# A change to a kernel

A Trainium2 kernel in raw Bass. Each change is traced through the code before it is run; then its result is given, and at the end why.

## The inputs

From the reference program:

~~~python
D_MODEL = 1024
BATCH = 1
SEQ = 1024
DEPTH = 2
HEAD_DIM = 64
N_MIXERS = 4
HEADS_PER_MIXER = D_MODEL // (N_MIXERS * HEAD_DIM)
GROUP_WIDTH = HEADS_PER_MIXER * HEAD_DIM
MIX_WIDTH = N_MIXERS * GROUP_WIDTH
BLOCK = 128
NORM_EPS = 1e-6
MLA_Q_RANK = 192
MLA_KV_RANK = 128
MLA_NOPE = 32
MLA_ROPE = 32
MLA_V = HEAD_DIM
ROPE_BASE = 10000.0
DILATED_PAIRS = ((128, 1), (512, 4), (2048, 16))
DIL_ALIGN = BLOCK * 16
SWA_WINDOW = 128
SWA_KV_HEADS = 2
SWA_GROUP = HEADS_PER_MIXER // SWA_KV_HEADS
N_GROUPS = 4
EXPERTS_PER_GROUP = 8
N_EXPERTS = N_GROUPS * EXPERTS_PER_GROUP
TOP_K = 2
D_EXPERT = 256
EXPERT_BLOCK = 128
IN_SPLITS = (MLA_Q_RANK, MLA_KV_RANK, MLA_ROPE, 3 * GROUP_WIDTH, 3 * GROUP_WIDTH, HEADS_PER_MIXER, GROUP_WIDTH, 2 * SWA_KV_HEADS * HEAD_DIM)
IN_WIDTH = sum(IN_SPLITS)
kernel_name = 'hybrid_headgroup_mla_dilated_fox_swa_hmoe'
_drawn_inputs = setup_inputs
def setup_inputs(seed: int = 0) -> dict:
    key = jax.random.key(seed)
    ks = jax.random.split(key, 20)
    def nrm(k, shape, scale):
        return jax.random.normal(k, shape, jnp.float32) * scale
    def gain(k, shape):
        return 1.0 + 0.02 * jax.random.normal(k, shape, jnp.float32)
    H = HEADS_PER_MIXER
    return {
        'x': nrm(ks[0], (BATCH, SEQ, D_MODEL), 1.0),
        'norm1_g': gain(ks[1], (DEPTH, D_MODEL)),
        'w_in': nrm(ks[2], (DEPTH, D_MODEL, IN_WIDTH), D_MODEL ** -0.5),
        'mla_gcq': gain(ks[3], (DEPTH, MLA_Q_RANK)),
        'mla_gckv': gain(ks[4], (DEPTH, MLA_KV_RANK)),
        'mla_wuq': nrm(ks[5], (DEPTH, MLA_Q_RANK, H * (MLA_NOPE + MLA_ROPE)), MLA_Q_RANK ** -0.5),
        'mla_wukv': nrm(ks[6], (DEPTH, MLA_KV_RANK, H * (MLA_NOPE + MLA_V)), MLA_KV_RANK ** -0.5),
        'qk_gq': gain(ks[7], (DEPTH, N_MIXERS, HEAD_DIM)),
        'qk_gk': gain(ks[8], (DEPTH, N_MIXERS, HEAD_DIM)),
        'fox_bf': 2.0 + 0.5 * jax.random.normal(ks[9], (DEPTH, H), jnp.float32),
        'sink': nrm(ks[10], (DEPTH, H), 0.5),
        'w_o': nrm(ks[11], (DEPTH, MIX_WIDTH, D_MODEL), 0.5 * MIX_WIDTH ** -0.5),
        'norm2_g': gain(ks[12], (DEPTH, D_MODEL)),
        'w_rg': nrm(ks[13], (DEPTH, D_MODEL, N_GROUPS), D_MODEL ** -0.5),
        'b_rg': nrm(ks[14], (DEPTH, N_GROUPS), 0.01),
        'w_re': nrm(ks[15], (DEPTH, D_MODEL, N_EXPERTS), D_MODEL ** -0.5),
        'b_re': nrm(ks[16], (DEPTH, N_EXPERTS), 0.01),
        'w1': nrm(ks[17], (DEPTH, N_EXPERTS, D_MODEL, D_EXPERT), D_MODEL ** -0.5),
        'w3': nrm(ks[18], (DEPTH, N_EXPERTS, D_MODEL, D_EXPERT), D_MODEL ** -0.5),
        'w2': nrm(ks[19], (DEPTH, N_EXPERTS, D_EXPERT, D_MODEL), D_EXPERT ** -0.5),
    }
def setup_inputs(seed=0):
    import zlib
    import numpy as np
    out = dict(_drawn_inputs(seed))
    spreads = {}
    factors = {'norm1_g': 2.763,
     'mla_gcq': 6.918,
     'mla_gckv': 5.742,
     'qk_gq': 3.596,
     'qk_gk': 4.575,
     'sink': 8.0}
    for name, (base, spread) in spreads.items():
        noise = np.random.default_rng([zlib.crc32(name.encode()), seed]).standard_normal(out[name].shape)
        drawn = base * np.exp(spread * noise) if base else spread * noise
        out[name] = jnp.asarray(drawn.astype(out[name].dtype))
    for name, factor in factors.items():
        out[name] = (out[name] * factor).astype(out[name].dtype)
    return out
~~~

## The kernel

This version passes the check below. Parts that the changes do not touch are left out, as marked.

~~~python
import itertools
from contextlib import ExitStack
import concourse.bass as bass
from concourse import mybir
ALU = mybir.AluOpType
ACT = mybir.ActivationFunctionType
AX = mybir.AxisListType
F32 = mybir.dt.float32
I32 = mybir.dt.int32
U32 = mybir.dt.uint32
P = 128
EPS = 1e-6
NEG = -1e30
HD = 64
HEADS = 4
MIXERS = 4
NQR, NKV, NROPE, NNOPE = 192, 128, 32, 32
GW = HEADS * HD
# ... lines 19 to 21 left out
AUG = HD + 2
EARLY = (8, 3, 2 * HEADS * HD, 2 * MIXERS, HEADS, HEADS)
# ... lines 24 to 26 left out
        self.sem, self.per_pass = sem, per_pass
    def at(self, done, k):
        return done * self.per_pass + k
def trunk(nc, ins, consts, scratch, out):
    x_in = ins["x"]
    _, SEQ, D = x_in.shape
    L = ins["w_o"].shape[0]
    NT = SEQ // P
# ... lines 35 to 48 left out
    with ctx:
# ... lines 50 to 59 left out
        ident, ones, upto, before = (fixed[:, n * P:(n + 1) * P] for n in range(4))
        iota = fixed[:, 4 * P:5 * P]
        after = itertools.accumulate((5 * P, NT * NROPE, 1, 2 * NT, 1, 1))
# ... lines 63 to 69 left out
        gain_a = gain_a.rearrange("p (h c) -> p h c", c=HD)
# ... lines 71 to 74 left out
        ssq = sb("ssq", [P, NT, 30])
        rs = sb("rs", [P, NT, 30])
        eif, rr, rel, gates = (ssq[:, :, :].rearrange("p t n -> p (t n)")[:, 2 * NT * a:2 * NT * (a + 1)].rearrange(
            "p (t k) -> p t k", k=2) for a in range(4))
        fg = sb("fg", [P, NT, HEADS])
        fox = sb("fox", [P, 3, NT, HEADS])
        cum = sb("cum", [P, NT, HEADS])
# ... lines 82 to 88 left out
        s.NT = NT
# ... lines 90 to 133 left out
        s.before = before
        s.consts = consts
        s.cos_sin = cos_sin
        s.cum = cum
        s.eps = eps
        s.fg = fg
        s.fox = fox
        s.gain_qk = gain_qk
        s.gates = gates
        s.ident = ident
# ... lines 144 to 155 left out
        s.rs = rs
        s.rx = rx
        s.ssq = ssq
# ... lines 159 to 164 left out
        s.den_dram, s.cum_dram = scratch["den"], scratch["cum"]
# ... lines 166 to 178 left out
        for layer in range(L):
# ... lines 180 to 201 left out
def load_w_in(sp, s, g, layer, chunks=range(len(CHUNKS))):
# ... lines 203 to 208 left out
    NT = s.NT
# ... lines 210 to 241 left out
    half = s.NT // 2
# ... lines 243 to 254 left out
def project(nc, s, g, layer, block):
    P_, NT, KT = P, s.NT, s.KT
# ... lines 257 to 277 left out
    def blockfn(block):
        @block.sync
        def _(sp):
# ... lines 281 to 295 left out
            for t in range(NT):
# ... lines 297 to 305 left out
                elif t + 2 < NT:
# ... lines 307 to 311 left out
        def _(pe):
            def transpose_x(i, j):
                wait_x(pe, i, j)
                xs = x_t[j].rearrange("p (q k) -> p k q", k=KT)
                for k in range(KT):
                    mm = pe.transpose(bk[3 + k // 4][:, (k % 4) * P:(k % 4 + 1) * P], xs[:, k, :], s.ident[:, :])
                mm.then_inc(g.xT.sem, 1)
            def tile(i, j, last):
                t = 2 * i + j
                def chunk(c):
# ... lines 322 to 325 left out
                    elif t == 0:
# ... lines 327 to 346 left out
                for n, (a, b) in enumerate(((0, 128), (128, 192), (192, 320))):
                    mm = pe.transpose(bk[5][0:b - a, n * P:(n + 1) * P], lat[j][:, a:b], s.ident[:, :])
# ... lines 349 to 366 left out
        def _(act):
# ... lines 368 to 375 left out
            def head_roots(after, out, squares):
                act.wait_ge(g.red.sem, after)
                nc.scalar.activation(out, squares, ACT.Sqrt, scale=1.0 / HD,
                                     bias=s.eps[:, 0:1]).then_inc(g.hrt.sem, 1)
            def tile(i, j, last):
                t = 2 * i + j
                def evac(c):
# ... lines 383 to 388 left out
                    elif c < 3:
                        dst = pm[1][:, t, (c - 1) * 384:c * 384]
                    elif c < 5:
# ... lines 392 to 394 left out
                    if c == 4:
                        nc.scalar.activation(s.fg[:, t, :], bk[b][:, 384:388], ACT.Copy,
                                             scale=s.rx[:, j, 2:3]).then_inc(g.mo.sem, 1)
                    nc.scalar.activation(dst, bk[b][:, 0:(384 if c == 4 else CHUNKS[c])], ACT.Copy,
# ... lines 399 to 411 left out
                if t > 0:
                    head_roots(g.red.at(layer, t), s.rs[:, t - 1, :], s.ssq[:, t - 1, :])
                evac(2)
                evac(3)
                if last:
                    head_roots(g.red.at(layer, t + 1), s.rs[:, t, 8:16], s.ssq[:, t, 8:16])
# ... lines 418 to 421 left out
                for n in range(3):
                    q = 64 if n == 1 else P
                    nc.scalar.activation(latT[j][0:q, n, :], bk[5][0:q, n * P:(n + 1) * P], ACT.Copy,
# ... lines 425 to 427 left out
            nc.scalar.activation(s.junk[:, 1:2], s.eps[:, 0:1], ACT.Copy).then_inc(g.mo.sem, 3)
# ... lines 429 to 434 left out
            def last_head_roots():
                head_roots(g.red.at(layer, NT + 1), s.rs[:, NT - 1, 16:30], s.ssq[:, NT - 1, 16:30])
                head_roots(g.red.at(layer, NT + 2), s.rs[:, NT - 1, 0:8], s.ssq[:, NT - 1, 0:8])
            s.last_head_roots = last_head_roots
        @block.vector
        def _(dve):
# ... lines 441 to 467 left out
            def sum_squares(after, out, squares):
                dve.wait_ge(g.sq.sem, after)
                nc.vector.tensor_reduce(out, squares.rearrange("p (h c) -> p h c", c=HD), AX.X,
# ... lines 471 to 474 left out
            def tile(i, j, last):
# ... lines 476 to 480 left out
                if t > 0:
                    head_scales(g.hrt.at(layer, t), s.rs[:, t - 1, :])
                if last:
                    sum_squares(g.sq.at(layer, 4 * t + 1), s.ssq[:, t, 8:16], sqb[:, 512:1024])
# ... lines 485 to 487 left out
                kva = bk[7][:, 0:384].rearrange("p (h c) -> p h c", h=HEADS)
                ka = pa[:, GW:2 * GW].rearrange("p (h c) -> p h c", h=HEADS)
                if last:
                    head_scales(g.hrt.at(layer, NT), s.rs[:, t, 8:16])
# ... lines 492 to 499 left out
                nc.vector.tensor_scalar(pa[:, 2 * GW:3 * GW].rearrange("p (h c) -> p h c", h=HEADS),
                                        kva[:, :, NNOPE:NNOPE + HD], s.rl[:, j, 2, 1:2], None,
                                        ALU.mult).then_inc(g.ao.sem, 1)
                nc.vector.tensor_tensor(ka[:, :, NNOPE:HD],
                                        bcast(lat[j][:, 320:352].unsqueeze(1), [P, HEADS, NROPE]),
                                        bcast(s.ones[:, 0:NROPE].unsqueeze(1), [P, HEADS, NROPE]),
                                        ALU.mult).then_inc(g.ao.sem, 1)
                if not last:
                    sum_squares(g.sq.at(layer, 4 * t + 4), s.ssq[:, t, :], sqb)
# ... lines 509 to 518 left out
            nc.vector.tensor_scalar(s.gain_qk[:, 0:MIXERS], s.gain_raw[:, 0:MIXERS], -HD ** -0.5, None,
# ... lines 520 to 522 left out
            def last_sums():
                sum_squares(g.sq.at(layer, 4 * NT - 1), s.ssq[:, NT - 1, 16:30], sqb[:, 1024:1920])
                sum_squares(g.sq.at(layer, 4 * NT), s.ssq[:, NT - 1, 0:8], sqb[:, 0:512])
            def last_scales():
                head_scales(g.hrt.at(layer, NT + 1), s.rs[:, NT - 1, 16:30])
                head_scales(g.hrt.at(layer, NT + 2), s.rs[:, NT - 1, 0:8])
            s.last_sums, s.last_scales = last_sums, last_scales
        @block.gpsimd
        def _(pool):
# ... lines 532 to 537 left out
            def scale(t, m):
                n = 8 if m < 3 else 6
                heads = pm[m][:, t, 0:HD * n].rearrange("p (h c) -> p h c", c=HD)
                nc.gpsimd.tensor_tensor(heads, heads, bcast(s.rs[:, t, 8 * m:8 * m + n].unsqueeze(2), [P, n, HD]),
                                        ALU.mult).then_inc(g.sc.sem, 1)
            def rotate(t):
# ... lines 544 to 547 left out
                hv = qk.rearrange("p (h c) -> p h c", c=HD)
# ... lines 549 to 580 left out
PAIRS = MIXERS * HEADS // 2
# ... lines 582 to 584 left out
FOX_AT = 3
class Item:
    def __init__(self, m, qb, j, bank, at):
# ... lines 588 to 591 left out
        self.bank, self.at = bank, at
class Step:
    def __init__(self, i, pair, k, blocks, last):
        self.i, self.pair, self.k, self.last = i, pair, k, last
# ... lines 596 to 598 left out
        self.items, at = [], 0
        for n, qb in enumerate(blocks):
            for j in range(2):
                self.items.append(Item(self.m, qb, j, n, at))
                at += self.items[-1].nb
        self.count = at
        self.both = any(x.nk > 512 for x in self.items)
        self.slot = i % 3
        self.groups = [(g, min(4, at - g)) for g in range(0, at, 4)]
def plan_steps(nt):
    steps = []
    for pair in range(PAIRS):
        if pair // 2 == 3:
            blocks = [[qb, qb + 1] for qb in range(0, nt, 2)]
        else:
            blocks = [[qb, qb + 1] for qb in range(0, nt // 2, 2)] + [[qb] for qb in range(nt // 2, nt)]
        for k, b in enumerate(blocks):
            steps.append(Step(len(steps), pair, k, b, k == len(blocks) - 1))
    return steps
def plan_ring(steps):
    ring = [("qk", (0, q), "va"[q % 2]) for q in range(4)]
    for st in steps:
# ... lines 621 to 627 stand in the diff
    if st.k == 0 and st.pair > 0:
        out.append((st.pair - 1, 1))
    if st.k == 2:
        out.append((st.pair, 0))
    return out
def cum_at(st):
    return [(st.pair + 1, st.k)] if (st.pair + 1) // 2 == 2 and st.k < 2 else []
def heads_at(st):
    if st.pair + 1 == PAIRS:
        return []
    if st.window:
        return [(st.pair + 1, 2 * st.k + n) for n in range(2)] if st.k < 2 else []
    return [(st.pair + 1, st.k)] if st.k < 4 else []
def attend_signals(s):
    sig = s.counted
    NT = s.NT
    steps = plan_steps(NT)
    ring = plan_ring(steps)
    n = len(steps)
# ... lines 647 to 649 left out
    g.cd = sig("forget_tables_ready", HEADS)
# ... lines 651 to 659 left out
    g.tp = sig("ring_filled", len(ring))
    g.ra = sig("ring_emptied_scalar", sum(who == "a" for _, _, who in ring))
    g.rv = sig("ring_emptied_vector", sum(who == "v" for _, _, who in ring))
# ... lines 663 to 665 left out
    g.rd = sig("denominators_inverted", 2 * PAIRS)
    g.dw = sig("denominators_stored", 16 * 2 * PAIRS)
    g.dr = [sig(f"denominators_spread{j}", 32 * PAIRS) for j in range(2)]
    g.cw = sig("gate_sums_stored", 16)
    g.cu = [sig(f"gate_sums_spread{h}", 16) for h in range(HEADS)]
    g.on = sig("heads_out", 2 * PAIRS)
    g.nm = sig("heads_normalised", 2 * PAIRS)
    return g
def attend(nc, s, g, layer, block):
    NT, SEQ = s.NT, s.SEQ
    HALF = NT // 2
    bk, pm = s.banks, s.pm
    w = s.r_win
    steps = plan_steps(NT)
    ring = plan_ring(steps)
    ring_at = {(kind, key): n for n, (kind, key, _) in enumerate(ring)}
    def cut(at, n, count):
        return [w[:, at + j * n:at + (j + 1) * n] for j in range(count)]
    qT, kT = cut(2048, 1024, 2), cut(4096, 1024, 2)
    weights = cut(6144, 2048, 3)
    pT = cut(12288, 2048, 2)
    bias = cut(16384, 1024, 2)
    def spread_to(n):
# ... lines 689 to 694 stand in the diff
    causal = s.w_lat[:, 0:SEQ]
    mixT = s.r_tile[:, :].rearrange("p (t k n) -> p k t n", t=NT, k=8)
    s.w_o = s.r_proj[:, 0:8192].rearrange("p (k n) -> p k n", k=8)
    cum = s.cum[:, :, :]
    dilated = [cut(0, 1024, 2), bias]
    cum_keys = [cut(0, 1024, 2), [s.r_proj[:, 8192 + 1024 * j:9216 + 1024 * j] for j in range(2)]]
    cum_diag = [bias, [s.r_proj[:, 10240 + 1024 * j:11264 + 1024 * j] for j in range(2)]]
    gp = s.project_sems
    O = bk[7]
    def tab(st, x):
        if st.window:
            return bias[st.pair % 2][:, 2 * P * (x.j + 1) - x.nk:2 * P * (x.j + 1)]
        if st.m == 1:
            return dilated[st.pair % 2][x.j][:, SEQ - x.nk:SEQ]
        return causal[:, SEQ - x.nk:SEQ]
    def last_of(pair):
        return sum(st.pair <= pair for st in steps)
    def items_to(i):
        return sum(len(st.items) for st in steps[:i + 1])
    def step_of(pair, qb):
        return next(st for st in steps if st.pair == pair and qb in st.qbs)
    def emptied(n, who):
        return sum(w_ == who for _, _, w_ in ring[:n + 1])
    def wait_bank_empty(eng, n):
        who = ring[n][2]
        sem = g.ra if who == "a" else g.rv
        eng.wait_ge(sem.sem, sem.at(layer, emptied(n, who)))
    def ring_bank(kind, key):
        return bk[4 + ring_at[kind, key] % RING]
    def groups_done(i, who):
        n = ring_at["w", (i, len(steps[i].groups) - 1)]
        return emptied(n, who)
# ... lines 727 to 735 stand in the diff
        for j in range(2):
            sp.dma_start(spread_to(n)[HD * j:HD * (j + 1), :],
                         kept[j].rearrange("b q -> (b q)").partition_broadcast(HD)).then_inc(g.dr[n % 2].sem, 16)
    def normalise(pool, pair, half):
        n = 2 * pair + half
        mine = mixT[:, 2 * MIXER_OF[pair // 2] + pair % 2, HALF * half:HALF * (half + 1), :]
        pool.wait_ge(g.on.sem, g.on.at(layer, n + 1))
        pool.wait_ge(g.dr[n % 2].sem, g.dr[n % 2].at(layer, 32 * (n // 2 + 1)))
        nc.gpsimd.tensor_tensor(mine, mine, spread_to(n).rearrange("p (t n) -> p t n", n=P),
                                ALU.mult).then_inc(g.nm.sem, 1)
    s.spread_denominators, s.normalise = spread_denominators, normalise
    @block.sync
    def _(sp):
        sp.wait_ge(gp.mm.sem, gp.mm.at(layer, 6 * NT - 5))
        for h in range(2):
            sp.dma_start(dilated[0][h], s.consts["dilated"][h]).then_inc(g.dil[0].sem, 16)
        sp.wait_ge(gp.mm.sem, gp.mm.at(layer, 6 * NT))
        for h in range(2):
            sp.dma_start(dilated[1][h], s.consts["dilated"][2 + h]).then_inc(g.dil[1].sem, 16)
        sp.wait_ge(gp.am.sem, gp.am.at(layer, NT))
        sp.dma_start(causal, s.consts["causal"]).then_inc(g.causal.sem, 16)
        for st in steps:
            if st.k == 0 and st.pair == 2:
                sp.wait_ge(g.cw.sem, g.cw.at(layer, 16))
                sp.wait_ge(g.pv.sem, g.pv.at(layer, last_of(1)))
                for h in range(HEADS):
                    sp.dma_start(cum_keys[h // 2][h % 2].rearrange("p (t n) -> p t n", n=P),
                                 s.cum_dram[layer, :, h].partition_broadcast(P)).then_inc(g.cu[h].sem, 16)
            if st.k == 0 and st.pair == 4:
                sp.wait_ge(g.pv.sem, g.pv.at(layer, last_of(3)))
                sp.dma_start(s.w_o, s.ins["w_o"][layer].rearrange("(k p) n -> p k n", p=P)).then_inc(g.wo.sem, 16)
            if st.k == 0 and st.pair == 5:
                sp.wait_ge(g.mx.sem, g.mx.at(layer, items_to(last_of(4) - 1)))
                for x in range(2):
# ... lines 770 to 779 stand in the diff
    def _(pe):
        def take(kind, key):
            n = ring_at[kind, key]
            if n >= RING:
                wait_bank_empty(pe, n - RING)
            return bk[4 + n % RING]
        def transpose_heads(pair, q):
            a, half = q // 2, q % 2
            m, x = MIXER_OF[pair // 2], pair % 2
            pe.wait_ge(gp.sc.sem, gp.sc.at(layer, 4 * (NT - 1) + (4, 1, 2, 3)[m]))
            bank = take("qk", (pair, q))
            for t in range(4 * half, 4 * half + 4):
                if a == 0 or m < 3:
                    heads = pm[m][:, t, GW * a + P * x:GW * a + P * (x + 1)]
                    mm = pe.transpose(bank[:, t % 4 * P:(t % 4 + 1) * P], heads, s.ident[:, :])
                else:
                    for j in range(2):
                        mm = pe.matmul(bank[HD * j:HD * (j + 1), t % 4 * P:(t % 4 + 1) * P],
                                       pm[m][:, t, GW + HD * x:GW + HD * (x + 1)], s.ident[:, :],
                                       start=True, stop=True)
            mm.then_inc(g.tp.sem, 1)
        def sum_fox():
            bank = take("fox", 0)
            pe.wait_ge(g.fxd.sem, g.fxd.at(layer, 3))
            ls = s.fox[:, 1]
            pe.matmul(bank[:, 0:NT * HEADS], s.upto[:, :], ls.rearrange("p t h -> p (t h)"),
                      start=True, stop=False)
            for t in range(NT - 1):
                left = NT - 1 - t
                mm = pe.matmul(bank[:, (t + 1) * HEADS:NT * HEADS], s.ones[:, :],
# ... lines 810 to 815 stand in the diff
                pe.wait_ge(g.rv.sem, g.rv.at(layer, emptied(ring_at["qk", (st.pair, 3)], "v")))
                if st.i == 0:
                    pe.wait_ge(g.ra.sem, g.ra.at(layer, 2))
            if st.i > 0:
                pe.wait_ge(g.mx.sem, g.mx.at(layer, items_to(st.i - 1)))
            for n, qb in enumerate(st.qbs):
                two = st.items[2 * n:2 * n + 2]
                at, nk = two[0].kb0 * P, two[0].nk
                for c in range(0, nk, 512):
                    cw = min(512, nk - c)
                    for it in two:
                        rows = slice(HD * it.j, HD * (it.j + 1))
                        mm = pe.matmul(bk[2 * it.j + it.bank + c // 512][:, 0:cw],
                                       qT[x][rows, qb * P:(qb + 1) * P], kT[x][rows, at + c:at + c + cw],
                                       start=True, stop=True)
            mm.then_inc(g.lg.sem, 1)
        def transpose_weights(st, n):
            at, count = st.groups[n]
            ready = sum(it.at < at + count for it in st.items)
            pe.wait_ge(g.ex.sem, g.ex.at(layer, items_to(st.i - 1) + ready))
            bank = take("w", (st.i, n))
            for b in range(count):
                mm = pe.transpose(bank[:, b * P:(b + 1) * P],
                                  weights[st.slot][:, (at + b) * P:(at + b + 1) * P], s.ident[:, :])
            mm.then_inc(g.tp.sem, 1)
        def values(st):
            pe.wait_ge(g.ra.sem, g.ra.at(layer, groups_done(st.i, "a")))
            if len(st.groups) > 1:
                pe.wait_ge(g.rv.sem, g.rv.at(layer, groups_done(st.i, "v")))
            if st.qbs[0] % HALF == 0 and st.i > 0:
                pe.wait_ge(g.on.sem, g.on.at(layer, 2 * st.pair + st.qbs[0] // HALF))
            for n, qb in enumerate(st.qbs):
                two = st.items[2 * n:2 * n + 2]
                for b in range(two[0].nb):
                    for it in two:
                        h = 2 * (st.pair % 2) + it.j
                        v0 = 384 + HD * (st.pair % 2) if st.window else 2 * GW + HD * h
                        mm = pe.matmul(O[HD * it.j:HD * (it.j + 1), qb % HALF * P:(qb % HALF + 1) * P],
                                       pm[st.m][:, it.kb0 + b, v0:v0 + HD],
                                       pT[st.i % 2][:, (it.at + b) * P:(it.at + b + 1) * P],
                                       start=b == 0, stop=b == it.nb - 1)
            mm.then_inc(g.pv.sem, 1)
        pe.wait_ge(gp.mo.sem, gp.mo.at(layer, 7 * NT + 3))
        transpose_heads(0, 0)
        transpose_heads(0, 1)
        pe.wait_ge(gp.ao.sem, gp.ao.at(layer, 4 * NT + 1))
        transpose_heads(0, 2)
        transpose_heads(0, 3)
        for i in range(AHEAD):
            logits(steps[i])
        for st in steps:
            if st.i + AHEAD < len(steps):
                logits(steps[st.i + AHEAD])
            for n in range(len(st.groups)):
                transpose_weights(st, n)
            if st.i > 0:
# ... lines 872 to 880 stand in the diff
            h = 2 * (pair % 2) + j
            pool.wait_ge(g.cu[h].sem, g.cu[h].at(layer, 16))
            nc.gpsimd.tensor_tensor(cum_diag[pair % 2][j].rearrange("p (t n) -> p t n", n=P),
                                    cum_keys[pair % 2][j].rearrange("p (t n) -> p t n", n=P),
                                    bcast(causal[:, SEQ - P:SEQ].unsqueeze(1), [P, NT, P]),
                                    ALU.add).then_inc(g.cd.sem, 1)
        for st in steps:
            for pair, half in norm_at(st):
                if 2 * pair + half < 2 * PAIRS - 2:
                    normalise(pool, pair, half)
            for pair, j in cum_at(st):
                if pair == 4 and j == 0:
                    pool.wait_ge(g.causal.sem, g.causal.at(layer, 16))
                within_blocks(pair, j)
    @block.scalar
    def _(act):
        act.wait_ge(gp.gq.sem, gp.gq.at(layer, 1))
        for q in (1, 3):
            a, half = q // 2, q % 2
            act.wait_ge(g.tp.sem, g.tp.at(layer, q + 1))
            nc.scalar.activation((qT, kT)[a][0][:, 512 * half:512 * half + 512], ring_bank("qk", (0, q)), ACT.Copy,
                                 scale=s.gain_qk[:, MIXERS * a + MIXER_OF[0]:MIXERS * a + MIXER_OF[0] + 1]).then_inc(
                                     g.ra.sem, 1)
        def forget_gates():
            act.wait_ge(g.fxd.sem, g.fxd.at(layer, 1))
            nc.scalar.activation(s.fox[:, 1], s.fox[:, 0], ACT.Abs).then_inc(g.fxa.sem, 1)
            act.wait_ge(g.fxa.sem, g.fxa.at(layer, 1))
            nc.scalar.activation(s.fox[:, 1], s.fox[:, 1], ACT.Exp, scale=-1.0).then_inc(g.fxa.sem, 1)
            act.wait_ge(g.fxa.sem, g.fxa.at(layer, 2))
            nc.scalar.activation(s.fox[:, 2], s.fox[:, 1], ACT.Ln, bias=s.ones[:, 0:1]).then_inc(g.fxa.sem, 1)
# ... lines 911 to 915 left out
                else:
                    act.wait_ge(g.mx.sem, g.mx.at(layer, items_to(st.i - 1) + n + 1))
                p = weights[st.slot][:, it.at * P:(it.at + it.nb) * P]
                top = (floor if st.window else negmax)[:, x, it.j, it.qb:it.qb + 1]
                nc.scalar.activation(p, p, ACT.Exp, bias=top, scale=-1.0,
                                     accum_out=den[:, x, it.j, it.qb:it.qb + 1]).then_inc(g.ex.sem, 1)
        def weights_out(st, n):
            at, count = st.groups[n]
            act.wait_ge(g.tp.sem, g.tp.at(layer, ring_at["w", (st.i, n)] + 1))
            if n == 0 and st.i >= 2:
                act.wait_ge(g.pv.sem, g.pv.at(layer, st.i - 1))
            nc.scalar.activation(pT[st.i % 2][:, at * P:(at + count) * P],
                                 ring_bank("w", (st.i, n))[:, 0:count * P], ACT.Copy).then_inc(g.ra.sem, 1)
        def heads_done(pair, half):
            act.wait_ge(g.pv.sem, g.pv.at(layer, step_of(pair, HALF * (half + 1) - 1).i + 1))
            if pair + half == 0:
                act.wait_ge(gp.sc.sem, gp.sc.at(layer, 4 * NT))
                if layer > 0:
                    for j in range(2):
# ... lines 935 to 940 stand in the diff
                h = 2 * x + j
                ins = nc.scalar.activation(sinkexp[:, x, j, b], floor[:, x, j, b], ACT.Exp,
                                           bias=s.sink_b[:, h:h + 1])
            ins.then_inc(g.sk.sem, 1)
        for i in range(AHEAD):
            exponentials(steps[i])
        for st in steps:
            for n in range(0, len(st.groups), 2):
                weights_out(st, n)
                if n == 0 and st.i + AHEAD < len(steps):
                    exponentials(steps[st.i + AHEAD])
            if st.window and st.k % 2 == 1:
                sink_terms(st.pair % 2, st.k // 2)
            for pair, half in norm_at(st):
                heads_done(pair, half)
            if st.i == 0:
                s.last_head_roots()
                forget_gates()
        heads_done(PAIRS - 1, 1)
    @block.vector
    def _(dve):
        def heads_out(pair, q):
            a, half, m = q // 2, q % 2, MIXER_OF[pair // 2]
            dve.wait_ge(g.tp.sem, g.tp.at(layer, ring_at["qk", (pair, q)] + 1))
            nc.vector.tensor_scalar((qT, kT)[a][pair % 2][:, 512 * half:512 * half + 512],
                                    ring_bank("qk", (pair, q)),
                                    s.gain_qk[:, MIXERS * a + m:MIXERS * a + m + 1], None,
                                    ALU.mult).then_inc(g.rv.sem, 1)
        def forget_and_max(st):
            x = st.pair % 2
            lower = [it for it in st.items if it.qb > 0]
            for it in lower:
                at, nk = 512 * it.bank, it.nk - P
# ... lines 974 to 980 left out
            for it in st.items:
                at, nk = 512 * it.bank, it.nk - P
# ... lines 983 to 987 left out
        def bias_and_max(st):
# ... lines 989 to 998 left out
            if st.i >= 3:
                last = ring_at["w", (st.i - 3, len(steps[st.i - 3].groups) - 1)]
                dve.wait_ge(g.tp.sem, g.tp.at(layer, last + 1))
# ... lines 1002 to 1004 left out
            for n, it in enumerate(st.items):
                at = 512 * it.bank
# ... lines 1007 to 1012 left out
                    dve.wait_ge(g.mx.sem, g.mx.at(layer, items_to(st.i - 1) + n + 1))
                    nc.vector.scalar_tensor_tensor(
                        out=floor[:, x, :, it.qb], in0=s.sink_b[:, 2 * x:2 * x + 2], scalar=-1.0,
                        in1=negmax[:, x, :, it.qb], op0=ALU.mult, op1=ALU.min).then_inc(g.nf.sem, 1)
        def weights_out(st, n):
            at, count = st.groups[n]
            dve.wait_ge(g.tp.sem, g.tp.at(layer, ring_at["w", (st.i, n)] + 1))
            if st.i >= 2:
                dve.wait_ge(g.pv.sem, g.pv.at(layer, st.i - 1))
            nc.vector.tensor_copy(pT[st.i % 2][:, at * P:(at + count) * P],
                                  ring_bank("w", (st.i, n))[:, 0:count * P]).then_inc(g.rv.sem, 1)
        def invert(pair, half):
            m, x = MIXER_OF[pair // 2], pair % 2
            b = slice(HALF * half, HALF * (half + 1))
            dve.wait_ge(g.ex.sem, g.ex.at(layer, items_to(step_of(pair, HALF * (half + 1) - 1).i)))
            if m == 3:
                dve.wait_ge(g.sk.sem, g.sk.at(layer, 2 * x + half + 1))
                nc.vector.tensor_tensor(den[:, x, :, b], den[:, x, :, b], sinkexp[:, x, :, b],
                                        ALU.add).then_inc(g.sa.sem, 1)
# ... lines 1032 to 1038 stand in the diff
            if step == 0:
                dve.wait_ge(gp.mo.sem, gp.mo.at(layer, 7 * NT + 3))
                nc.vector.tensor_tensor(s.fox[:, 0], s.fg[:, :, :],
                                        bcast(s.fox_b[:, :].unsqueeze(1), [P, NT, HEADS]),
                                        ALU.add).then_inc(g.fxd.sem, 1)
                s.last_sums()
            elif step == 1:
                s.last_scales()
            elif step == 2:
                dve.wait_ge(g.fxa.sem, g.fxa.at(layer, 3))
                nc.vector.tensor_scalar(s.fox[:, 1], s.fox[:, 0], 0.0, None, ALU.min).then_inc(g.fxd.sem, 1)
                dve.wait_ge(g.fxd.sem, g.fxd.at(layer, 2))
                nc.vector.tensor_tensor(s.fox[:, 1], s.fox[:, 1], s.fox[:, 2], ALU.subtract).then_inc(g.fxd.sem, 1)
            elif step == FOX_AT:
# ... lines 1053 to 1058 stand in the diff
        for i in range(AHEAD):
            bias_and_max(steps[i])
        for st in steps:
            early = [key for key in norm_at(st) if MIXER_OF[key[0] // 2] != 3]
            for pair, half in early:
                invert(pair, half)
            if st.i + AHEAD < len(steps):
                bias_and_max(steps[st.i + AHEAD])
            for pair, half in norm_at(st):
                if (pair, half) not in early:
                    invert(pair, half)
            for n in range(1, len(st.groups), 2):
                weights_out(st, n)
            for pair, q in heads_at(st):
                heads_out(pair, q)
            last_heads(st.i)
        invert(PAIRS - 1, 1)
def over_pairs(eng, n, body, peeled=1):
    for i in range(peeled):
# ... lines 1078 to 1092 left out
def plan_units(experts_n):
# ... lines 1094 to 1097 left out
    for kind in ORDER:
        if kind == "T":
            i = next(triples)
            for f in (ALONE + 2 * i, ALONE + 2 * i + 1):
                units.append(Unit(f, [f, FULL + i], [quarters[:3], quarters[3:]]))
        else:
            i = next(shared)
            units.append(Unit(FULL + i, [first_shared + 2 * i, first_shared + 2 * i + 1], [[(0, HD)], [(HD, P)]]))
# ... lines 1106 to 1113 left out
    for n, u in enumerate(units):
        u.sets, u.loads = [place[r] for r in u.ranks], []
        for r in u.ranks:
            if left_by[r] == n and todo:
                c, use = place[r]
                place[todo[0]] = (c, use + 1)
                u.loads.append((c, todo.pop(0)))
# ... lines 1121 to 1124 left out
def route_signals(s):
    sig = s.counted
    NT, E = s.NT, s.E
# ... lines 1128 to 1153 left out
    g.rd = sig("ranked_counts_out", 1)
# ... lines 1155 to 1174 left out
    g.to = sig("tokensT_ready", 2 * U)
# ... lines 1176 to 1190 left out
    g.st = sig("output_stored", 16 * NT)
# ... lines 1192 to 1194 left out
    at = s.KT * s.coff[-1] + s.KT * CHUNKS[-1] - 2 * n
# ... lines 1196 to 1202 left out
def route_experts(nc, s, g, layer):
    NT, KT, D, R, NG, E, F = s.NT, s.KT, s.D, s.R, s.NG, s.E, s.F
# ... lines 1205 to 1214 left out
    at = [12288]
    def take(n, dt=F32):
        at[0] += n
        assert at[0] <= 14848
        return w[:, at[0] - n:at[0]].bitcast(dt)
    w_r = take(KT * R).rearrange("p (k n) -> p k n", k=KT)
    gl, gm, em = (take(8 * NT).rearrange("p (t n) -> p t n", t=NT) for _ in range(3))
    lg, gi, ei = [take(E) for _ in range(2)], [take(8, U32) for _ in range(2)], [take(8, U32) for _ in range(2)]
    masked, other, gif = [take(E) for _ in range(2)], [take(NG) for _ in range(2)], [take(1) for _ in range(2)]
    masks = [take(2 * E).rearrange("p (k e) -> p k e", k=2) for _ in range(2)]
    both, upto_now = [take(E) for _ in range(2)], [take(E) for _ in range(2)]
    prod = [take(2 * E).rearrange("p (k e) -> p k e", k=2) for _ in range(2)]
    place1_all = take(4 * P)
    place1 = [place1_all[:, 2 * P * j:2 * P * (j + 1)].rearrange("p (k n) -> p k n", k=2) for j in range(2)]
    code = [take(2 * P).rearrange("p (k n) -> p k n", k=2) for _ in range(2)]
    dg, eg, sums = [take(NG) for _ in range(2)], [take(NG) for _ in range(2)], [take(4) for _ in range(2)]
    kept = s.rs[:, :, :].rearrange("p t n -> p (t n)")
    slot_rows, slot_gates = kept[:, 0:2 * E].bitcast(I32), kept[:, 2 * E:4 * E]
    next_code, next_place = code[0][:, 0, :], code[0][:, 1, :]
    slots_t, rank_of, ids = take(P), take(2 * E + 4), take(E, I32)
    key_row, keys, above, limits = (take(E) for _ in range(4))
    key, count_of, rank, alone, limit = (take(1) for _ in range(5))
    row_less, pair_limit = take(U), take(2 * NT)
    cnt = take(2)
    turned = [w[:, a:a + P] for a in (22272, 22272 + P)]
    both_parts = take(R)
    cnti = take(1, I32)
# ... lines 1242 to 1269 left out
    with nc.Block() as block:
        @block.sync
        def _(sp):
# ... lines 1273 to 1278 left out
            s.spread_denominators(sp, PAIRS - 1, 1)
# ... lines 1280 to 1342 left out
        def _(pool):
            for half in range(2):
                s.normalise(pool, PAIRS - 1, half)
# ... lines 1346 to 1376 left out
        def _(pe):
            def project_part(t, part):
# ... lines 1379 to 1381 left out
                if part == 3 and t % (NT // 2) == 0:
                    normal = s.attend_sems.nm
                    pe.wait_ge(normal.sem, normal.at(layer, 2 * PAIRS - 1 + t // (NT // 2)))
# ... lines 1385 to 1389 left out
            def transpose_h(t):
# ... lines 1391 to 1395 left out
                for k in range(KT):
                    mm = pe.transpose(bk[4 + k // 4][:, (k % 4) * P:(k % 4 + 1) * P], xs[:, k, :], s.ident[:, :])
                mm.then_inc(g.hT.sem, 1)
            def router_logits(t):
# ... lines 1400 to 1402 left out
                for k in range(KT):
                    part = HD * (k % 2)
# ... lines 1405 to 1407 left out
            def turn_logits(t):
                pe.wait_ge(g.lc.sem, g.lc.at(layer, t + 1))
                pe.matmul(bk[6][:, 0:R], turned[t % 2][0:HD + R, :], both_parts[0:HD + R, :], start=True,
# ... lines 1411 to 1435 left out
            def rank_slots(bank, c, rows, block):
                to, of = bank[:, E * c:E * c + U], rank_of[rows, E * block:E * block + E]
# ... lines 1438 to 1444 left out
                for h in range(2):
                    mm = pe.matmul(to[HD * h:HD * (h + 1), FULL:U], slots_t[rows, 0:HD], halves[:, h, :],
# ... lines 1447 to 1453 left out
            pe.matmul(bk[7][:, 0:P], s.ident[:, :], bcast(s.junk[:, 0:1], [P, P]), start=True, stop=False)
# ... lines 1455 to 1489 left out
            pe.matmul(bk[4][:, 2 * E:3 * E], bcast(limit[0:2 * E, :], [2 * E, P]), s.ident[0:2 * E, 0:E],
                      start=True, stop=True).then_inc(g.rd.sem, 1)
# ... lines 1492 to 1494 left out
            with passes(pe):
                done = count(pe)
                def transpose_tokens(n):
# ... lines 1498 to 1500 left out
                    for k in range(KT):
                        mm = pe.transpose(bk[k // 4][:, (k % 4) * P:(k % 4 + 1) * P], xs[:, k, :], s.ident[:, :])
# ... lines 1503 to 1536 left out
                for n in range(U):
# ... lines 1538 to 1545 left out
                    for k in range(F // P):
                        mm = pe.transpose(bk[4][:, k * P:(k + 1) * P], hid[n % 2][:, k * P:(k + 1) * P],
                                          s.ident[:, :])
# ... lines 1549 to 1556 left out
        def _(act):
# ... lines 1558 to 1574 left out
            def copy_turned(t):
# ... lines 1576 to 1578 left out
                nc.scalar.activation(turned[t % 2][0:HD + R, :], bk[5][0:HD + R, 0:P], ACT.Copy).then_inc(g.lc.sem, 1)
# ... lines 1580 to 1583 left out
            with passes(act):
                done = count(act)
                def first_half(n):
# ... lines 1587 to 1590 left out
                    nc.scalar.activation(y_t[j][:, 0:512], bk[6][:, :], ACT.Copy,
                                         scale=slot_gates[:, col:col + 1]).then_inc(g.ya.sem, 1)
                act.wait_ge(g.sg.sem, g.sg.at(done, 1) + layer)
                for n in range(U):
# ... lines 1595 to 1601 left out
                    nc.scalar.activation(hidT[j], bk[4][:, 0:F].rearrange("p (k n) -> p k n", n=P),
                                         ACT.Copy).then_inc(g.ho.sem, 1)
# ... lines 1604 to 1612 left out
        def _(dve):
# ... lines 1614 to 1619 left out
            def evac_hT(t):
                dve.wait_ge(g.hT.sem, g.hT.at(layer, t + 1))
                if t == 1:
                    normal = s.attend_sems.nm
                    dve.wait_ge(normal.sem, normal.at(layer, 2 * PAIRS))
# ... lines 1625 to 1631 left out
            def choose(t):
                j = t % 2
                n = [0]
                def step(ins):
                    n[0] += 1
                    ins.then_inc(g.ch.sem, 1)
                def link(ins):
                    step(ins)
# ... lines 1640 to 1642 left out
                step(v.scalar_tensor_tensor(out=gl[:, t, 0:NG], in0=bk[6][:, 0:NG], scalar=rr[:, t, 0:1],
# ... lines 1644 to 1657 left out
                step(v.tensor_scalar(masks[j][:, 0, :], s.iota[:, 0:E], eif[:, t, 0:1], None, ALU.is_equal))
                link(v.tensor_scalar(masks[j][:, 1, :], s.iota[:, 0:E], eif[:, t, 1:2], None, ALU.is_equal))
                link(v.tensor_tensor(both[j], masks[j][:, 0, :], masks[j][:, 1, :], ALU.add))
                step(v.tensor_tensor(upto_now[j], upto_now[1 - j], both[j], ALU.add))
# ... lines 1662 to 1665 left out
            def place(t):
                j = t % 2
                n = [0]
                def step(ins):
                    n[0] += 1
                    ins.then_inc(g.pl.sem, 1)
                def link(ins):
                    step(ins)
# ... lines 1674 to 1676 left out
                for k in range(2):
                    step(v.tensor_scalar(code[j][:, k, 0:E], masks[j][:, k, :], s.targets[:, 2 * t + k:2 * t + k + 1],
# ... lines 1679 to 1684 left out
                step(v.tensor_scalar(place1[j][:, 0, :], s.iota, rel[:, t, 0:1], None, ALU.is_equal))
                step(v.tensor_scalar(place1[j][:, 1, :], s.iota, rel[:, t, 1:2], None, ALU.is_equal))
                assert n[0] == PLACE_STEPS, n[0]
            def weigh(t):
                j = t % 2
                n = [0]
                def step(ins):
                    n[0] += 1
                    ins.then_inc(g.gv.sem, 1)
                def link(ins):
                    step(ins)
# ... lines 1696 to 1701 left out
                for k in range(2):
                    step(v.tensor_scalar(code[j][:, k, 2 * E:3 * E], masks[j][:, k, :], gates[:, t, k:k + 1], None,
                                         ALU.mult))
                step(v.tensor_scalar(code[j][:, :, 3 * E:4 * E], masks[j], rr[:, t, 0:1], None, ALU.mult))
                assert n[0] == GATE_STEPS, n[0]
            def rank_experts():
                n = [0]
                def step(ins):
                    n[0] += 1
                    ins.then_inc(g.rk.sem, 1)
                def link(ins):
                    step(ins)
# ... lines 1714 to 1717 left out
                step(v.tensor_copy(count_of, bk[2][:, E:E + 1]))
                link(v.scalar_tensor_tensor(out=key, in0=bk[2][:, E:E + 1], scalar=64.0, in1=s.key_col, op0=ALU.mult,
                                            op1=ALU.add))
                link(v.tensor_scalar(above, keys, key, None, ALU.is_gt))
                link(v.tensor_reduce(rank, above, AX.X, ALU.add))
                step(v.tensor_scalar(rank_of[0:3 * E, 0:E], s.iota[0:3 * E, 0:E], rank[0:3 * E, :], None,
                                     ALU.is_equal))
                step(v.tensor_scalar(rank_of[3 * E:P, E:2 * E], s.iota[3 * E:P, 0:E], rank[3 * E:P, :], None,
                                     ALU.is_equal))
                link(v.tensor_scalar(alone, rank, float(ALONE), None, ALU.is_lt))
                step(v.scalar_tensor_tensor(out=limit, in0=rank, scalar=float(FULL), in1=alone, op0=ALU.is_lt,
# ... lines 1729 to 1745 left out
            v.tensor_tensor(both_parts, s.ident[:, 0:R], s.ident[:, HD:HD + R], ALU.add).then_inc(g.bp.sem, 1)
# ... lines 1747 to 1765 left out
            dve.wait_ge(g.rd.sem, g.rd.at(layer, 1))
# ... lines 1767 to 1770 left out
            v.scalar_tensor_tensor(out=cnt[0:1, 1:2], in0=bk[4][0:1, E + FULL:E + FULL + 1], scalar=LONG / HD,
# ... lines 1772 to 1783 left out
            flat = [a[:, :, :].rearrange("p t k -> p (t k)") for a in (rel, eif, gates, rr)]
            with passes(dve):
# ... lines 1786 to 1801 left out
                def lower_places():
# ... lines 1803 to 1807 left out
                    link(1, v.tensor_tensor(here, bcast(s.iota[:, 0:E].unsqueeze(1), [P, n, E]),
                                            bcast(flat[1].unsqueeze(2), [P, n, E]), ALU.is_equal))
                    link(2, v.tensor_tensor(here, here, bcast(limits.unsqueeze(1), [P, n, E]), ALU.mult))
                    link(3, v.tensor_reduce(pair_limit, here, AX.X, ALU.add))
                    link(4, v.scalar_tensor_tensor(out=flat[0], in0=flat[0], scalar=-float(HD), in1=pair_limit,
                                                   op0=ALU.add, op1=ALU.subtract))
                def next_slots(i):
# ... lines 1815 to 1817 left out
                    v.tensor_scalar(next_place, s.iota, flat[0][:, here], None, ALU.is_equal)
                    for c, val in ((0, s.targets), (2, flat[2]), (3, flat[3])):
                        ins = v.tensor_scalar(next_code[:, E * c:E * (c + 1)], s.iota[:, 0:E], flat[1][:, here],
# ... lines 1821 to 1860 left out
def tables(seq, experts_n):
# ... lines 1862 to 1864 left out
    slopes = 2.0 ** (-8.0 * np.arange(1, 2 * HEADS + 1) / (2 * HEADS))
# ... lines 1866 to 1871 left out
    dilated = [np.where(mult > 0, np.log(np.maximum(mult, 1)) - sl * dist, NEG) for sl in slopes[HEADS:]]
    near = p[:, None] + P - np.arange(2 * P)[None, :]
    window = [np.where((near >= 0) & (near < P), -sl * near, NEG) for sl in slopes[:HEADS]]
# ... lines 1875 to 1880 left out
    fixed = [np.eye(P), np.ones((P, P)), p[:, None] <= p[None, :], p[:, None] < p[None, :],
             np.tile(p, (P, 1)), cs.reshape(P, -1), p[:, None] % HD == 0, targets,
# ... lines 1883 to 1889 left out
def laid_out(inputs):
# ... lines 1891 to 1904 left out
    raw = [np.concatenate([ones, np.tile(a[:, 1:].transpose(0, 2, 1), (1, P // HD, 1))], 2) for a in (gq, gk)]
    heads = [to_all(np.tile(a[:, 0], (1, HEADS))) for a in (gq, gk)]
# ... lines 1907 to 1911 left out
def kernel(**inputs):
# ... lines 1913 to 1917 left out
    for name, a in [*((name, inputs[name]) for name in _INS), *laid_out(inputs).items()]:
        a = np.ascontiguousarray(a)
        arrays["in_" + name] = a
        ins[name] = nc.dram_tensor("in_" + name, a.shape, F32, kind="ExternalInput").ap()
# ... lines 1922 to 1926 left out
    scratch = {
        "h": nc.dram_tensor("residual", (seq, d), F32, kind="Internal").ap(),
        "den": nc.dram_tensor("denominators", (depth, 2 * PAIRS, 2, seq // P // 2, P), F32, kind="Internal").ap(),
        "cum": nc.dram_tensor("gate_sums", (depth, seq // P, HEADS, P), F32, kind="Internal").ap(),
        "y": nc.dram_tensor("expert_rows", (2 * seq, d), F32, kind="Internal").ap(),
# ... lines 1932 to 1935 left out
~~~

## The check

Each version is built for the chip and then run in the instruction-level simulator with its race detector on. The run must end, and the outputs must be finite and agree with the reference within bounds. A version can fail by a data race, a semaphore race, a deadlock, NaN or inf, wrong values, a read of memory that it has not written, or a refusal by the build. The simulator fills memory that was never written with NaN and refuses most reads of bytes that still belong to an earlier tile.

## Change 1, to the kernel above

~~~diff
--- before.py
+++ after.py
@@ -621,7 +621,10 @@
         for n in range(len(st.groups)):
             ring.append(("w", (st.i, n), "a" if n % 2 == 0 else "v"))
         ring += [("qk", key, "v") for key in heads_at(st)]
+        ring += [("norm", key, "a") for key in norm_at(st)]
         ring += [("fox", 0, "v")] if st.i == FOX_AT else []
+        ring += [("cum", 0, "v")] if st.i == FOX_AT + 1 else []
+    ring.append(("norm", (PAIRS - 1, 1), "a"))
     return ring
 def norm_at(st):
     out = []
@@ -689,6 +692,8 @@
         if n >= 2 * PAIRS - 4:
             return s.r_proj[:, 11264 + 512 * (n % 2):11776 + 512 * (n % 2)]
         return (w[:, 18432:18944], s.gain_a.rearrange("p h c -> p (h c)"))[n % 2]
+    flat = [a[:, :, :].rearrange("p t n -> p (t n)") for a in (s.rs, s.ssq)]
+    turned_den, turned_cum = [a[0:2 * HALF, HD:HD + P] for a in flat], flat[1][0:NT * HEADS, HD:HD + P]
     small = w[:, 18944:19104].rearrange("p (a x j b) -> p a x j b", a=5, x=2, j=2)
     negmax, floor, den, sinkexp, _ = (small[:, n] for n in range(5))
     rden = w[:, 19072:19104].rearrange("p (n i) -> p n i", n=4)
@@ -727,9 +732,8 @@
     def spread_denominators(sp, pair, half):
         n = 2 * pair + half
         kept = s.den_dram[layer, n]
-        sp.wait_ge(g.rd.sem, g.rd.at(layer, n + 1))
-        sp.dma_start(kept.rearrange("j b q -> q (j b)"), rden[:, 2 * (pair % 2) + half, :],
-                     allow_slow_non_contiguous=True).then_inc(g.dw.sem, 16)
+        sp.wait_ge(g.ra.sem, g.ra.at(layer, emptied(ring_at["norm", (pair, half)], "a")))
+        sp.dma_start(kept.rearrange("j b q -> (j b) q"), turned_den[n % 2]).then_inc(g.dw.sem, 16)
         sp.wait_ge(g.dw.sem, g.dw.at(layer, 16 * (n + 1)))
         if n >= 2:
             sp.wait_ge(g.nm.sem, g.nm.at(layer, n - 1))
@@ -770,10 +774,9 @@
                     for j in range(2):
                         sp.dma_start(bias[x][:, 2 * P * j:2 * P * (j + 1)], s.consts["window"][2 * x + j]).then_inc(
                             g.win[x].sem, 16)
-            if st.i == FOX_AT:
-                sp.wait_ge(g.rv.sem, g.rv.at(layer, emptied(ring_at["fox", 0], "v")))
-                sp.dma_start(s.cum_dram[layer].rearrange("t h p -> p (t h)"), cum.rearrange("p t h -> p (t h)"),
-                             allow_slow_non_contiguous=True).then_inc(g.cw.sem, 16)
+            if st.i == FOX_AT + 1:
+                sp.wait_ge(g.rv.sem, g.rv.at(layer, emptied(ring_at["cum", 0], "v")))
+                sp.dma_start(s.cum_dram[layer].rearrange("t h p -> (t h) p"), turned_cum).then_inc(g.cw.sem, 16)
             for pair, half in norm_at(st):
                 spread_denominators(sp, pair, half)
     @block.tensor
@@ -810,6 +813,14 @@
                                bcast(ls[:, t:t + 1, :], [P, left, HEADS]),
                                start=False, stop=(t == NT - 2))
             mm.then_inc(g.tp.sem, 1)
+        def turn_cum():
+            bank = take("cum", 0)
+            pe.wait_ge(g.rv.sem, g.rv.at(layer, emptied(ring_at["fox", 0], "v")))
+            pe.transpose(bank[0:NT * HEADS, 0:P], cum.rearrange("p t h -> p (t h)"), s.ident[:, :]).then_inc(g.tp.sem, 1)
+        def turn_denominators(pair, half):
+            bank = take("norm", (pair, half))
+            pe.wait_ge(g.rd.sem, g.rd.at(layer, 2 * pair + half + 1))
+            pe.transpose(bank[0:2 * HALF, 0:P], rden[:, 2 * (pair % 2) + half, :], s.ident[:, :]).then_inc(g.tp.sem, 1)
         def logits(st):
             x = st.pair % 2
             if st.k == 0:
@@ -872,9 +883,14 @@
                 values(steps[st.i - 1])
             for pair, q in heads_at(st):
                 transpose_heads(pair, q)
+            for pair, half in norm_at(st):
+                turn_denominators(pair, half)
             if st.i == FOX_AT:
                 sum_fox()
+            if st.i == FOX_AT + 1:
+                turn_cum()
         values(steps[-1])
+        turn_denominators(PAIRS - 1, 1)
     @block.gpsimd
     def _(pool):
         def within_blocks(pair, j):
@@ -935,6 +951,14 @@
                         act.wait_ge(gp.xs[j].sem, gp.xs[j].at(layer, 0))
             nc.scalar.activation(mixT[:, 2 * MIXER_OF[pair // 2] + pair % 2, HALF * half:HALF * (half + 1), :],
                                  O.rearrange("p (t n) -> p t n", n=P), ACT.Copy).then_inc(g.on.sem, 1)
+            n = 2 * pair + half
+            act.wait_ge(g.tp.sem, g.tp.at(layer, ring_at["norm", (pair, half)] + 1))
+            if n >= 2:
+                act.wait_ge(g.dw.sem, g.dw.at(layer, 16 * (n - 1)))
+            if n == 1:
+                act.wait_ge(g.cw.sem, g.cw.at(layer, 16))
+            nc.scalar.activation(turned_den[n % 2], ring_bank("norm", (pair, half))[0:2 * HALF, 0:P],
+                                 ACT.Copy).then_inc(g.ra.sem, 1)
         def sink_terms(x, half):
             b = slice(HALF * half, HALF * (half + 1))
             for j in range(2):
@@ -1032,7 +1056,7 @@
                 dve.wait_ge(g.sa.sem, g.sa.at(layer, 2 * x + half + 1))
             n = 2 * pair + half
             if n >= 4:
-                dve.wait_ge(g.dw.sem, g.dw.at(layer, 16 * (n - 3)))
+                dve.wait_ge(g.tp.sem, g.tp.at(layer, ring_at["norm", divmod(n - 4, 2)] + 1))
             nc.vector.reciprocal(rden[:, 2 * x + half, :].rearrange("p (j b) -> p j b", j=2),
                                  den[:, x, :, b]).then_inc(g.rd.sem, 1)
         def last_heads(step):
@@ -1053,6 +1077,9 @@
                 dve.wait_ge(g.tp.sem, g.tp.at(layer, ring_at["fox", 0] + 1))
                 nc.vector.tensor_copy(cum, ring_bank("fox", 0)[:, 0:NT * HEADS].rearrange(
                     "p (t h) -> p t h", h=HEADS)).then_inc(g.rv.sem, 1)
+            elif step == FOX_AT + 1:
+                dve.wait_ge(g.tp.sem, g.tp.at(layer, ring_at["cum", 0] + 1))
+                nc.vector.tensor_copy(turned_cum, ring_bank("cum", 0)[0:NT * HEADS, 0:P]).then_inc(g.rv.sem, 1)
         dve.wait_ge(gp.gq.sem, gp.gq.at(layer, 1))
         for q in (0, 2):
             heads_out(0, q)
~~~

### Trace

**Step 1. The diff, hunk by hunk.**
1. `plan_ring` gains `("norm", key, "a")` after the `qk` entries, `("cum", 0, "v")` at step 4 (`FOX_AT + 1`), and a final `("norm", (PAIRS - 1, 1), "a")`.
2. New views: `turned_den` = `rs[0:8, 64:192]` and `ssq[0:8, 64:192]` (flat columns); `turned_cum` = `ssq[0:32, 64:192]`.
3. `spread_denominators` waits on `g.ra` instead of `g.rd` and stores `turned_den[n % 2]` contiguously.
4. The cum store moves from step 3 to step 4 and reads `turned_cum`.
5. PE gains `turn_cum` and `turn_denominators`, writing ring banks and incrementing `g.tp`.
6. The PE loop calls them.
7. ScalarE's `heads_done` gains waits on `tp`, `dw`, `cw` and a copy to `turned_den`, incrementing `g.ra`.
8. VectorE's `invert` waits on `tp` of norm n-4 instead of `dw`.
9. VectorE copies the cum bank to `turned_cum` at step 4, incrementing `g.rv`.

**Step 2. Shapes and operands.** NT = 8, HALF = 4, HEADS = 4. Flattened `rs` and `ssq` hold 240 columns, so 64:192 is inside. `rden` is 32 columns cut with n=4, so each slot has 8 columns, matching `bank[0:2 * HALF, 0:P]`. `cum` gives [128, 32], turned to [32, 128]. Both turns take a [128, M] input and the 128x128 identity, like `bk[5][0:b - a, ...]`; the Trainium skill describes this as a matmul against identity with PSUM output. ScalarE and VectorE then read PSUM and write fp32 SBUF, both legal, all starting at partition 0. DMA reads only SBUF. Every operand is allowed.

**Step 3. Do the stored rows land in the right order?** `rden` is written as `"p (j b) -> p j b"`, so row j*4+b of the turn holds head j, block b. The target `"j b q -> (j b) q"` uses the same order. For cum, row t*4+h matches `"t h p -> (t h) p"`. The readers, `kept[j]` and `s.cum_dram[layer, :, h]`, are unchanged, so they see the same DRAM contents.

**Step 4. Does ring order equal PE order and emptier order?** PE per step: weight groups, `values` (no ring entry), heads, norm, fox, cum. The plan has that order. The final norm follows `values(steps[-1])`, the last plan entry. ScalarE: even groups, then `heads_done`, so "a" counts rise as planned. VectorE: odd groups, `heads_out`, `last_heads`, so "v" counts match w, qk, fox, cum. Signal totals come from `len(ring)` and sums over it. Each of `tp`, `ra`, `rv` is raised by one engine, so no count can be met by foreign increments.

**Step 5. First trips, run for deadlock.** `bk[4 + n % RING]` with `O = bk[7]` leaves at most three banks; three is taken. A non-window pair has six steps. At i=2 the block is [4]: 10 tiles, three groups, entries w0(a), w1(v), w2(a), qk(v), norm(a).
- Norm's bank needs w1 emptied. VectorE at i=2 does early `invert(0, 0)`, `bias_and_max`, then `weights_out(1)`; nothing there needs the norm turn.
- PE then waits `rd` 1, given by that invert, which needs exponentials of steps 0 and 1, run earlier.
- ScalarE's `heads_done(0, 0)` waits `pv` 2; PE issued `values(steps[1])` before the turn. It also waits all scales, released by VectorE's `last_scales` at step 1.

At i=3, w2 needs the norm bank emptied, which ScalarE does at the end of i=2. At i=4, block [6], four groups then cum: cum needs w1 emptied by VectorE before `last_heads(4)`, and `rv` of fox from step 3. The chain moves.

**Step 6. The middle and late trips.** At i=6, ScalarE's n=1 waits `cw` 16; SP issues that store at i=4, after VectorE's step 4, and SP reaches it having finished only n=0. For n=2 the wait is `dw` 16, store 0. For n it is store n-2, several steps back on SP; SP's gate there is `nm` n-3, from Pool's earlier normalisations.

Could the window pairs lock, since their `invert` is late? At pair 6, k=2, VectorE's late invert needs `sk` from `sink_terms` at k=1, done by ScalarE an iteration earlier. `bias_and_max(st + AHEAD)` precedes it, and PE issues `logits(steps[st.i + AHEAD])` at the head of the iteration, before the turn. Late invert comes before `weights_out` of the odd groups, and does not depend on it. At the end: `invert(PAIRS - 1, 1)` raises `rd` 16, PE turns, ScalarE waits `dw` for n=13, and the route block's SP takes `spread_denominators(sp, PAIRS - 1, 1)` on `ra`. For n=14 SP needs `nm` 13, which is Pool's n=12, and `< 2 * PAIRS - 2` permits that one.

**Step 7. Is `rs` still live when n=0 overwrites columns 64:192?** Those columns are tiles 2 to 6. Pool's `scale` reads them. `act.wait_ge(gp.sc.sem, gp.sc.at(layer, 4 * NT))` under `if pair + half == 0` stands before the new copy and covers every scale, which in turn followed the roots and reciprocals. The late tile 7 work sits at 210:240, disjoint.

**Step 8. Is `ssq` still live at VectorE's step 4?** ScalarE's square roots read it. `last_scales` on VectorE at step 1 waits `hrt` NT+2, past every root. Columns 0:64 alone serve `eif, rr, rel, gates`. Then ScalarE's n=1 overwrites rows 0:8 of the same columns: `if n == 1: act.wait_ge(g.cw.sem, g.cw.at(layer, 16))` follows the full DMA increment, which followed VectorE's copy through `rv`. That pair is ordered.

**Step 9. Reuse of the staging rows and `rden`.** Parity buffers: the write of n waits `dw` 16*(n-1). SP waits `dw` 16*(n+1) after each store, so stores never overlap and the count means store n-2 landed; the Trainium skill says only the full 16 shows that. `rden` slot 2*(pair % 2)+half repeats every four n; `divmod(n - 4, 2)` is (pair-2, half), whose turn has read it. Dropping the old `dw` wait is right because the DMA no longer reads `rden`.

**Step 10. The route phase and layer 1.** `slot_gates` is `rs` columns 64:128, overlapping `turned_den[0]` of n=14. SP's `dw` wait for n=14 stands in attention, before routing work, so that DMA has finished. n=15 lies in `ssq` 64:192, which the printed route views do not touch. Some route lines are left out and are not guessed at.

**Step 11. PSUM reuse.** `take` waits for the bank's third-previous entry to be emptied, so no reader shares the bank with a turn. `sum_fox` ends its accumulation before VectorE's copy, and the cum turn waits that copy.

**Step 12. Weighing.** No fault was found. The riskiest access is ScalarE's n=1 write into `ssq`, shared with `turned_cum`; the `cw` wait closes it. For `rs` it is the `gp.sc` wait of 4*NT. The forecast is that the change passes, with residual doubt in left-out lines that might use these columns.

Verdict before the run: it passes the check (chance of passing: 88 in 100).

### Result

The version passed the check. It also gave the right result on a Trainium2 chip.

## Why change 1 passed

A near version failed with a data race:

~~~text
RaceCondition: Single-core race (core 0)
WRITE(ssq) without proper synchronization with prior op READ(ssq) that updates denominators_stored to 256, but this WRITE only waited on denominators_stored >= 240. The prior op is SDMA packets on HWDGE queue of SP (qSPDynamicHW) engines 0,1,2,3,4,5,6,7 (#91 on engine 0).
Prior Instruction I-4493 :  SP DMACopy wait:S[ring_emptied_scalar]>=92 out=[dt.float32@denominators_set+15360:[[128, 8], [1, 128]]] in=[dt.float32@ssq_set:[[240, 8], [1, 128]]] queue=qSPDynamicHW mode=Copy oob_is_err=True cce_op=AluOpType.bypass single_packet=False ant_dge_precooked=True  update:S[denominators_stored]+=16
[cut]
~~~

From that version to this one:

~~~diff
--- before.py
+++ after.py
@@ -694,5 +694,5 @@
         return (w[:, 18432:18944], s.gain_a.rearrange("p h c -> p (h c)"))[n % 2]
     flat = [a[:, :, :].rearrange("p t n -> p (t n)") for a in (s.rs, s.ssq)]
-    turned_den, turned_cum = [a[0:2 * HALF, 0:P] for a in flat], flat[1][0:NT * HEADS, 0:P]
+    turned_den, turned_cum = [a[0:2 * HALF, HD:HD + P] for a in flat], flat[1][0:NT * HEADS, HD:HD + P]
     small = w[:, 18944:19104].rearrange("p (a x j b) -> p a x j b", a=5, x=2, j=2)
     negmax, floor, den, sinkexp, _ = (small[:, n] for n in range(5))
~~~

The easiest place to break was the last denominator store. For n=15 `turned_den[1]` lies in `ssq`, and SP reads it in the route block, after attention has ended. There `eif, rr, rel, gates` use flat columns 0:64 of the same `ssq`, 16 each. The slice `a[0:2 * HALF, HD:HD + P]` keeps the staging rows in columns 64:192, so the two never share a byte.

The near version had `0:P`. Its message names the store of n=15: destination offset 15360 is 15 times 1024, and its wait of 92 on `ring_emptied_scalar` is layer 0's full count (2 + 74 weight groups + 16 turns). That store brings `denominators_stored` to 256. The `ssq` write had waited for 240, which shows the store of n=14 landed and says nothing of n=15. The writer is cut off; it is likely a routing write into columns 0:64, since only the column range differs between the versions.

The rule is from the message: an engine's write needs an ordered wait which shows that an SP DMA that reads those bytes has finished. The Trainium skill agrees that only the full 16 means a DMA has finished. Here separate columns make that wait unnecessary. The version passed in the simulator and gave the right result on the chip.

The trace in hindsight. The forecast was right. Step 10 decided it: "n=15 lies in `ssq` 64:192, which the printed route views do not touch", with step 8 giving columns 0:64 to `eif, rr, rel, gates`. The near run bears this out.

Step 12 ranks the n=1 write beside `turned_cum` as riskiest; the near failure lay at n=15 instead, a place step 10 had closed.

Step 5 takes RING as three, a value whose line is left out, and steps 5 and 11 rest on it. Step 8 relies on `head_scales`, whose body is left out. Step 10 admits unseen route lines. The pass settles these doubts for the simulator's run, including the deadlock question.

To carry over. When a change stages data for a late DMA store inside a buffer that the next phase reuses, compute the flat column ranges of both uses. If they overlap, look for a wait on the last store's full count before the next phase's first write, since a wait one store short does not cover it.
